# A change to a kernel

A Trainium2 kernel in Tile. Each change is traced through the code before it is run; then its result is given, and at the end why.

## The inputs

From the reference program:

~~~python
D_MODEL = 1024
BATCH = 1
SEQ = 1024
DEPTH = 1
GRID_W = 64
CTX_LEN = 256
N_HEADS = 8
HEAD_DIM = 64
ATTN_W = N_HEADS * HEAD_DIM
WIN_ROWS_MAX = 8
WIN_COLS = 16
FOURIER_GROUPS = 4
FOURIER_GROUP_DIM = 64
FOURIER_W = FOURIER_GROUPS * FOURIER_GROUP_DIM
CONV_W = 256
CONV_K = 31
N_BRANCHES = 3
NORM_EPS = 1e-6
IN_SIZES = (ATTN_W,) * 4 + (FOURIER_W,) * 2 + (CONV_W,) * 3 + (D_MODEL,) * N_BRANCHES
IN_W = sum(IN_SIZES)
kernel_name = 'hybrid_natten_fourier_conformer_prefix_block'
_drawn_inputs = setup_inputs
def setup_inputs(seed: int = 0) -> dict:
    key = jax.random.key(seed)
    ks = jax.random.split(key, 20)
    def nrm(k, shape, s):
        return jax.random.normal(k, shape, jnp.float32) * s
    return {
        'x': nrm(ks[0], (BATCH, SEQ, D_MODEL), 1.0),
        'c': nrm(ks[1], (BATCH, D_MODEL), 1.0),
        'ctx': nrm(ks[2], (BATCH, CTX_LEN, D_MODEL), 1.0),
        'c_ctx': nrm(ks[3], (D_MODEL,), 1.0),
        'w_mod': nrm(ks[4], (DEPTH, D_MODEL, 3 * D_MODEL), 0.5 * D_MODEL ** -0.5),
        'b_mod': nrm(ks[5], (DEPTH, 3 * D_MODEL), 0.01),
        'g_pre': 1.0 + nrm(ks[6], (DEPTH, D_MODEL), 0.02),
        'g_post': 1.0 + nrm(ks[7], (DEPTH, D_MODEL), 0.02),
        'w_in': nrm(ks[8], (DEPTH, D_MODEL, IN_W), D_MODEL ** -0.5),
        'rpb': nrm(ks[9], (DEPTH, N_HEADS, 2 * WIN_ROWS_MAX - 1, 2 * WIN_COLS - 1), 0.5),
        'w_four': nrm(ks[10], (DEPTH, FOURIER_W, FOURIER_W), FOURIER_W ** -0.5),
        'conv_dw': nrm(ks[11], (DEPTH, CONV_K, CONV_W), CONV_K ** -0.5),
        'conv_db': nrm(ks[12], (DEPTH, CONV_W), 0.01),
        'conv_ln_g': 1.0 + nrm(ks[13], (DEPTH, CONV_W), 0.02),
        'conv_ln_b': nrm(ks[14], (DEPTH, CONV_W), 0.01),
        'w_pw': nrm(ks[15], (DEPTH, CONV_W, CONV_W), CONV_W ** -0.5),
        'p_attn': nrm(ks[16], (DEPTH, ATTN_W, D_MODEL), ATTN_W ** -0.5),
        'p_four': nrm(ks[17], (DEPTH, FOURIER_W, D_MODEL), FOURIER_W ** -0.5),
        'p_conv': nrm(ks[18], (DEPTH, CONV_W, D_MODEL), CONV_W ** -0.5),
        'w_out': nrm(ks[19], (DEPTH, D_MODEL, D_MODEL), D_MODEL ** -0.5),
    }
def setup_inputs(seed=0):
    import zlib
    import numpy as np
    out = dict(_drawn_inputs(seed))
    spreads = {}
    factors = {'b_mod': 5.172,
     'g_pre': 6.523,
     'g_post': 25.982,
     'rpb': 5.323,
     'conv_db': 50.985,
     'conv_ln_g': 39.654,
     'conv_ln_b': 64.0}
    for name, (base, spread) in spreads.items():
        noise = np.random.default_rng([zlib.crc32(name.encode()), seed]).standard_normal(out[name].shape)
        drawn = base * np.exp(spread * noise) if base else spread * noise
        out[name] = jnp.asarray(drawn.astype(out[name].dtype))
    for name, factor in factors.items():
        out[name] = (out[name] * factor).astype(out[name].dtype)
    return out
~~~

## The kernel

This version passes the check below. Parts that the changes do not touch are left out, as marked.

~~~python
import math
from contextlib import ExitStack
import numpy as np
import concourse.bass as bass
import concourse.tile as tile
from concourse import mybir
from concourse._compat import with_exitstack
from concourse.masks import make_identity
F32 = mybir.dt.float32
F32R = mybir.dt.float32r
BF16 = mybir.dt.bfloat16
AF = mybir.ActivationFunctionType
ALU = mybir.AluOpType
PSUM = bass.MemoryType.PSUM
DRAM = bass.MemoryType.DRAM
P = 128
D = 1024
T = 1024
TC = 256
KT = D // P
EPS = 1e-6
NEG = -1.0e30
GW = 64
ROWS = T // GW
CONV_K = 31
PADL = CONV_K // 2
RPB_R0 = 5
RPB_ROWS = 26
RPB_PITCH = 32
# ... lines 30 to 32 left out
COL_BSH, COL_BSC, COL_GPRE, COL_C, COL_DB, COL_LG, COL_LB, COL_DW = 0, 8, 16, 24, 32, 34, 36, 38
NCOL = COL_DW + 2 * CONV_K
def dap(ap, offset, dims):
    return bass.AP(tensor=ap.tensor, offset=ap.offset + offset, ap=dims)
def f32(ap):
    return ap.bitcast(F32)
@with_exitstack
def block_kernel(ctx: ExitStack, tc: tile.TileContext, x, ctxt, cvec, cctx, wmodt, wgate,
                 rows2, cols, w_in, rpbp, w_four, w_pw, pst, w_out, masks, bdc, bds, dcos, dsin, out):
    nc = tc.nc
    pe, act, dve, pool, sp = nc.tensor, nc.scalar, nc.vector, nc.gpsimd, nc.sync
    def after(later, earlier):
        tc.add_manual_dep(later.ins, earlier.ins.name,
                          mybir.DependencyInfo(mybir.DependencyClass.NoSync, mybir.DependencyReason.DATA),
                          reason="issue order")
    def pools(stack, **kw):
        return stack.enter_context(tc.tile_pool(reuse_waits="tile", **kw))
    dpool = ctx.enter_context(tc.tile_pool(name="dpool", bufs=1, space=DRAM))
    vd = dpool.tile([T + TC, D], F32, name="vd")
    fcd = dpool.tile([8, P, T], F32, name="fcd")
    thd = dpool.tile([16, P, T], F32, name="thd")
    rsd = dpool.tile([1, T], F32, name="rsd")
    cst = ctx.enter_context(tc.tile_pool(name="cst", bufs=1))
    wp = ctx.enter_context(tc.tile_pool(name="wp", bufs=2))
    hstack = ctx.enter_context(ExitStack())
    hp = pools(hstack, name="hp", bufs=1)
    colt = cst.tile([P, NCOL], F32, name="colt")
    sp.dma_start(colt, cols)
    ident = cst.tile([P, P], F32, name="ident")
    make_identity(nc, ident)
    mhalf = cst.tile([P, 1], F32, name="mhalf")
    pool.memset(mhalf, -0.5)
    ones = cst.tile([P, P], F32, name="ones")
    pool.memset(ones, 1.0)
    hb = cst.tile([P, 4], F32, name="hb")
    dve.tensor_scalar(out=hb, in0=colt[:, COL_LG:COL_LG + 4], scalar1=0.5, scalar2=None, op0=ALU.mult)
    hh = [hp.tile([P, T], F32R, tag=f"hh{k}", name=f"hh{k}") for k in range(KT)]
    hl = [hp.tile([P, T], F32R, tag=f"hl{k}", name=f"hl{k}") for k in range(KT)]
    def split(src, hi, lo, lo_eng=None):
        return act.copy(hi, src), (lo_eng or pool).tensor_tensor(out=lo, in0=src, in1=f32(hi), op=ALU.subtract)
    wq = []
    held = []
    state = {"raw": 0, "spl": 0}
    def wreq(ap, k, n, parts=1):
        wq.append([ap, k, n, None, None, None, parts])
        return len(wq) - 1
    def emit_raw(i):
        while state["raw"] <= min(i, len(wq) - 1):
            e = wq[state["raw"]]
            t = wp.tile([P, e[1], e[2]], F32, tag="raw", bufs=2, name=f"raw{state['raw']}")
            sp.dma_start(t, e[0])
            e[3] = t
            state["raw"] += 1
    def emit_split(i):
        while state["spl"] <= min(i, len(wq) - 1):
# ... lines 88 to 93 left out
            e[4] = wp.tile([P, e[1], e[2]], F32R, tag="whi", name=f"whi{j}")
            e[5] = wp.tile([P, e[1], e[2]], F32R, tag="wlo", name=f"wlo{j}")
            for i in range(e[6]):
                ks = slice(i * e[1] // e[6], (i + 1) * e[1] // e[6])
                ops = split(e[3][:, ks], e[4][:, ks], e[5][:, ks])
                for op, prev in zip(ops, held):
                    after(op, prev)
            state["spl"] += 1
    def wget(i):
        emit_split(i)
        emit_raw(i + 1)
        emit_split(i + 1)
        emit_raw(i + 2)
        return wq[i][4], wq[i][5]
    def wcol(c0, parts=1):
        return wreq(w_in[:, c0:c0 + P].rearrange("(k p) c -> p k c", p=P), KT, P, parts)
    def mm3(ps, wh, wl, mh, ml, start, stop, **kw):
        pe.matmul(ps, wh, mh, start=start, stop=False, **kw)
        pe.matmul(ps, wh, ml, start=False, stop=False, **kw)
        pe.matmul(ps, wl, mh, start=False, stop=stop, **kw)
    def tokens_half(pm, wh, wl, half):
        ps = pm.tile([P, 512], F32, tag="m", name="ps")
        s = slice(half * 512, half * 512 + 512)
        for k in range(KT):
            mm3(ps, wh[:, k], wl[:, k], hh[k][:, s], hl[k][:, s], k == 0, k == KT - 1)
            if k % 2 == 1 and k < KT - 1:
                yield None
        yield ps
    def run(gen):
        ps = None
        for v in gen:
            if v is not None:
                ps = v
        return ps
# ... lines 128 to 133 left out
    def silu_row(src, tag):
        r = pz.tile([P, D], F32, tag="wmod", name=f"sr_{tag}", bufs=NB)[0:1]
        sp.dma_start(r, src)
        b = p0.tile([P, D], F32, name=f"sb_{tag}")
        for h in range(2):
            s = slice(h * 512, h * 512 + 512)
            ps = pst0.tile([P, 512], F32, tag="tp", name="ps")
            pe.matmul(ps, ones[0:1, :], r[:, s], start=True, stop=True)
            act.activation(b[:, s], ps, AF.Tanh, scale=0.5)
            dve.scalar_tensor_tensor(out=b[:, s], in0=b[:, s], scalar=1.0, in1=ps, op0=ALU.add, op1=ALU.mult)
        return b
    wts = {}
    def load_mod(kt):
        wts[kt] = []
        for s in range(2):
            t = pz.tile([P, D], F32, tag="wmod", name="wt", bufs=NB)
            sp.dma_start(t, wmodt[s * D + kt * P:s * D + (kt + 1) * P, :])
            wts[kt].append(t)
    def modulation(kt, row, av, sv):
        wt = wts[kt]
        jk = pz.tile([P, D], F32, tag="junk", name="jk", bufs=1)
        m = pz.tile([P, 1], F32, tag="mm", name="m")
# ... lines 156 to 164 left out
    def normed(src, i, pl, jp, jtag):
        xt = pl.tile([P, D], F32, name=f"x{i}")
        sp.dma_start(xt, src[i * P:(i + 1) * P, :])
        jk = jp.tile([P, D], F32, tag=jtag, name="sq", bufs=1)
        ss = pl.tile([P, 1], F32, tag="ss", name="ss", bufs=3)
        act.activation(jk, xt, AF.Square, accum_out=ss)
        ms = pl.tile([P, 1], F32, tag="ms", name="ms", bufs=3)
        dve.tensor_scalar(out=ms, in0=ss, scalar1=1.0 / D, scalar2=EPS, op0=ALU.mult, op1=ALU.add)
        rs = pl.tile([P, 1], F32, tag="rs", name="rs", bufs=3)
        pool.tensor_tensor(out=rs, in0=ms, in1=mhalf, op=ALU.pow)
        dve.tensor_scalar(out=xt, in0=xt, scalar1=rs, scalar2=None, op0=ALU.mult)
        return xt
    av = cst.tile([P, KT], F32, name="av")
    sv = cst.tile([P, KT], F32, name="sv")
    avc = cst.tile([P, KT], F32, name="avc")
    svc = cst.tile([P, KT], F32, name="svc")
    NB, LAG = 12, 3
# ... lines 182 to 187 left out
    c_ps = [[ps0.tile([P, 512], F32, name=f"c{c}_{h}") for h in range(2)] for c in range(3)]
    def w0_part(k):
        wr = pz.tile([P, 384], F32, tag="w0r", name="wr", bufs=3)
        sp.dma_start(wr, w_in[k * P:(k + 1) * P, CA0:CA0 + 384])
        w0[k] = [pz.tile([P, 384], F32R, tag=f"w0{x}", name=f"w0{x}", bufs=3) for x in "hl"]
        split(wr, *w0[k])
    def h_part(k, h):
        tp = pst0.tile([P, 512], F32, tag="tp", name="tp")
        for i in range(4):
            pe.transpose(tp[:, i * P:(i + 1) * P], xts[h * 4 + i][:, k * P:(k + 1) * P], ident)
        h32 = pz.tile([P, 512], F32, tag="h32", name="h32")
        s = slice(h * 512, h * 512 + 512)
        act.activation(h32, tp, AF.Identity, scale=av[:, k:k + 1], bias=sv[:, k:k + 1])
        return split(h32, hh[k][:, s], hl[k][:, s])
    def c_part(k, h):
        s = slice(h * 512, h * 512 + 512)
        for c in range(3):
            mm3(c_ps[c][h], w0[k][0][:, c * P:(c + 1) * P], w0[k][1][:, c * P:(c + 1) * P],
                hh[k][:, s], hl[k][:, s], k == 0, k == KT - 1)
# ... lines 207 to 210 left out
    for k in range(KT):
        if k + 1 < KT:
            load_mod(k + 1)
            w0_part(k + 1)
            mods.append(modulation(k + 1, crow, av, sv)[1])
        if k == 0:
            c_part(0, 0)
# ... lines 218 to 231 left out
    def wv(ch, kk):
        return wreq(w_in[kk * 512:(kk + 1) * 512, V0 + ch * 256:V0 + ch * 256 + 256]
                    .rearrange("(k p) c -> p k c", p=P), 4, 256, 2)
    def wdft(m, ch):
        return wreq(m[:, ch * 256:(ch + 1) * 256].rearrange("(k p) c -> p k c", p=P), 4, 256)
# ... lines 237 to 269 left out
    for b, d in [(1, 6)] + [(0, d) for d in range(0, 8, 2)]:
        pairs.append((b, d, [wcol((SA0, SF0)[b] + (d + i) * P, 0) for i in range(2)]))
    for d in range(8):
        i_p[d] = wreq(pst[:, d * P:(d + 1) * P].rearrange("(k p) c -> p k c", p=P), KT, P)
# ... lines 274 to 280 left out
    u = [cv.tile([P, T + CONV_K - 1], F32, name=f"u{c}") for c in range(2)]
    cacc = [cva.tile([P, T], F32, name=f"cacc{c}") for c in range(2)]
    for c in range(2):
        pool.memset(u[c][:, 0:PADL], 0.0)
        pool.memset(u[c][:, PADL + T:], 0.0)
    def glu(c, h, ca, cb):
        th = gt.tile([P, 512], F32, tag="gth", name="th")
        act.activation(th, cb, AF.Tanh, scale=0.5)
        s = slice(PADL + h * 512, PADL + h * 512 + 512)
        dve.scalar_tensor_tensor(out=u[c][:, s], in0=th, scalar=1.0, in1=ca, op0=ALU.add, op1=ALU.mult)
    dwt = cst.tile([P, 2 * CONV_K], F32, name="dwt")
    dve.tensor_scalar(out=dwt, in0=colt[:, COL_DW:COL_DW + 2 * CONV_K], scalar1=0.5, scalar2=None, op0=ALU.mult)
    def conv_gen(c):
        for k in range(CONV_K):
            w = dwt[:, c * CONV_K + k:c * CONV_K + k + 1]
            if k == 0:
                dve.tensor_scalar(out=cacc[c], in0=u[c][:, 0:T], scalar1=w,
                                  scalar2=colt[:, COL_DB + c:COL_DB + c + 1], op0=ALU.mult, op1=ALU.add)
            else:
                tc.keep_in_program_order(dve.scalar_tensor_tensor(
                    out=cacc[c], in0=u[c][:, k:k + T], scalar=w, in1=cacc[c], op0=ALU.mult, op1=ALU.add))
            yield
    for h in range(2):
        glu(0, h, c_ps[0][h], c_ps[2][h])
    ca1 = [cv.tile([P, 512], F32, name=f"ca1{h}") for h in range(2)]
# ... lines 306 to 308 left out
    def conv_all():
        for c in range(2):
            yield from conv_gen(c)
    conv = conv_all()
    def taps(n):
        for _ in range(n):
            next(conv, None)
# ... lines 316 to 318 left out
    held = []
    fx = ExitStack()
    kcp = pools(fx, name="kcp", bufs=1)
    kctx = [kcp.tile([P, 2, TC], F32R, name=f"kctx{p}") for p in range(4)]
    bx = ExitStack()
    hcp = pools(bx, name="hcp", bufs=1)
    ch_ = [hcp.tile([P, TC], F32R, name=f"ch{k}") for k in range(KT)]
    cl_ = [hcp.tile([P, TC], F32R, name=f"cl{k}") for k in range(KT)]
    yf = [hcp.tile([P, T], F32, name=f"yf{m}") for m in range(2)]
    fa = pools(bx, name="fa", bufs=1)
    uts = [fa.tile([P, T], F32, tag=f"fold{c}", name=f"ut{c}") for c in range(2)]
# ... lines 330 to 332 left out
    def put_k(dst, ps, s):
        for h_, (a, b) in enumerate(((0, 64), (64, 0))):
            act.activation(dst[a:a + 64, h_, s], ps[a:a + 64], AF.Copy, scale=0.125)
            dve.scalar_tensor_tensor(out=dst[b:b + 64, h_, s], in0=ps[a:a + 64], scalar=0.125,
                                     in1=f32(dst[a:a + 64, h_, s]), op0=ALU.mult, op1=ALU.subtract)
    def gate_tile(wi, pmx, tmp, pre, post):
        wh, wl = wget(wi)
        for h in range(2):
            for ps in tokens_half(pmx, wh, wl, h):
                if ps is None:
                    yield
            th = tmp.tile([P, 512], F32, tag="gth", name="th")
            act.activation(th, ps, AF.Tanh, scale=0.5)
            dve.scalar_tensor_tensor(out=th, in0=th, scalar=1.0, in1=ps, op0=ALU.add, op1=ALU.mult)
            s = slice(h * 512, h * 512 + 512)
            pool.tensor_tensor(out=post(s), in0=pre(s), in1=th, op=ALU.mult)
            yield
    def col_tile(wi, use):
        wh, wl = wget(wi)
        for h in range(2):
            for v in tokens_half(pm, wh, wl, h):
                if v is not None:
                    use(h, v)
                yield
    def value_part(ch, wi, tiles):
        wh, wl = wget(i_v[ch][wi])
        for t in range(10):
# ... lines 360 to 368 left out
            if wi == 1 and t % 2 == 1:
                for i in range(2):
                    vs = hb2["p"].tile([P, 2, 4, 64], F32R, tag="vs", name="vs")
                    psv = tiles[t // 2][:, i].rearrange("p (a b c) -> p a b c", a=2, b=2)
                    act.copy(vs[:, :, 0:4:3], psv)
                    dve.tensor_tensor(out=vs[:, :, 1:3], in0=psv, in1=f32(vs[:, :, 0:4:3]), op=ALU.subtract)
                    sp.dma_start(vd[(t - 1 + i) * P:(t + i) * P, ch * 512:(ch + 1) * 512],
                                 f32(vs.rearrange("p a b c -> p (a b c)")))
    def context_keys(p):
        wh, wl = wget(i_kc[p])
        ps = pm.tile([P, 256], F32, tag="m", name="ps")
        for k in range(KT):
            mm3(ps, wh[:, k], wl[:, k], ch_[k], cl_[k], k == 0, k == KT - 1)
            if k == 3:
                yield
        put_k(kctx[p], ps, slice(0, TC))
        yield
    def dft_part(ch, i, eo):
        wh, wl = wget(i_dft[ch][i])
        eo.append(pm.tile([P, 2, 256], F32, tag="m", name="eo"))
# ... lines 389 to 395 left out
        for m in range(2):
            pse, pso = eo[0][:, m], eo[1][:, m]
            es = b2.tile([P, 256], F32, tag="es", name="es")
            act.activation(es[:, 0:256:2], pse[:, 0:256:2], AF.Identity, bias=edge[m][:, 0:1])
            act.activation(es[:, 1:256:2], pse[:, 1:256:2], AF.Identity, bias=edge[m][:, 2:3])
            b = ch * 256
            dve.tensor_tensor(out=yf[m][:, b:b + 256], in0=es, in1=pso, op=ALU.subtract)
            if ch == 0:
                dve.tensor_tensor(out=yf[m][:, T - 1:T - 256:-1], in0=es[:, 1:], in1=pso[:, 1:], op=ALU.add)
            else:
                dve.tensor_tensor(out=yf[m][:, T - 256:T - 512:-1], in0=es, in1=pso, op=ALU.add)
                pool.tensor_copy(yf[m][:, 512:513], edge[m][:, 1:2])
    def put_th(row):
        def use(h, v):
            th = gt.tile([P, 512], F32, tag="gth", name="th")
            act.activation(th, v, AF.Tanh, scale=0.5)
            sp.dma_start(thd[row][:, h * 512:h * 512 + 512], th)
        return use
    hb2 = {}
    def main_b():
        for c in range(2):
            yield from col_tile(i_uf[c], lambda h, v: act.copy(uts[c][:, h * 512:h * 512 + 512], v))
        yield from col_tile(i_cb1, lambda h, v: glu(1, h, ca1[h], v))
        for ch in range(2):
            tiles = [pm.tile([P, 2, 256], F32, tag="m", name="ps") for _ in range(5)]
# ... lines 421 to 430 left out
        for m in range(2):
            yield from gate_tile(i_gf[m], pm, gt, lambda s: yf[m][:, s], lambda s: yf[m][:, s])
            sp.dma_start(fcd[4 + m], yf[m])
    main = main_b()
    tap = {"rate": 0.0, "acc": 0.0}
    def adv(n):
        for _ in range(n):
            next(main, None)
            tap["acc"] += tap["rate"]
            while tap["acc"] >= 1.0:
                tap["acc"] -= 1.0
                taps(1)
# ... lines 443 to 447 left out
    for k in range(KT):
        adv(1)
        tp = pt_.tile([P, 256], F32, tag="t", name="tp")
        for i in range(2):
            pe.transpose(tp[:, i * P:(i + 1) * P], cts[i][:, k * P:(k + 1) * P], ident)
        h32 = cz.tile([P, 256], F32, tag="h32", name="h32")
        act.activation(h32, tp, AF.Identity, scale=avc[:, k:k + 1], bias=svc[:, k:k + 1])
        split(h32, ch_[k], cl_[k])
    cxs.close()
    tap["rate"] = 0.7
# ... lines 458 to 461 left out
    def half_load(src, shape, tag, bp, b2, rtag=None):
        r = b2.tile(shape, F32, tag=rtag or f"cr{tag}", name=f"r_{tag}", bufs=2 if rtag else 1)
        sp.dma_start(r, src)
        hi = bp.tile(shape, F32R, name=f"h_{tag}")
        lo = bp.tile(shape, F32R, name=f"l_{tag}")
        split(r, hi, lo)
        return hi, lo
    wfh, wfl = half_load(w_four.rearrange("(k p) c -> p k c", p=P), [P, 2, 256], "wf", bp, b2)
    bch, bcl = half_load(bdc, [P, P], "bc", bp, b2)
    bsh, bsl = half_load(bds, [P, P], "bs", bp, b2)
    ef, of, alt = [], [], []
    def fold(c):
        ut = uts[c]
        e32 = b2.tile([P, 512], F32, tag="e32", name="e32", bufs=1)
        o32 = b2.tile([P, 512], F32, tag="o32", name="o32", bufs=1)
        rev = ut[:, T - 1:512:-1]
        dve.tensor_tensor(out=e32[:, 1:], in0=ut[:, 1:512], in1=rev, op=ALU.add)
        dve.tensor_tensor(out=o32[:, 1:], in0=ut[:, 1:512], in1=rev, op=ALU.subtract)
        pool.tensor_copy(e32[:, 0:1], ut[:, 0:1])
        pool.memset(o32[:, 0:1], 0.0)
        eh, el = bp.tile([P, 512], F32R, name=f"eh{c}"), bp.tile([P, 512], F32R, name=f"el{c}")
        oh, ol = bp.tile([P, 512], F32R, name=f"oh{c}"), bp.tile([P, 512], F32R, name=f"ol{c}")
        split(e32, eh, el)
        split(o32, oh, ol)
        ef.append((eh, el))
        of.append((oh, ol))
    def fold_alt(c):
        ut = uts[c]
        df = b2.tile([P, 512], F32, tag="e32", name="df", bufs=1)
        a32 = b2.tile([P, 2], F32, tag="a32", name="a32")
        pool.tensor_copy(a32[:, 0:1], ut[:, 512:513])
        dve.tensor_tensor(out=df, in0=ut[:, 0:T:2], in1=ut[:, 1:T:2], op=ALU.subtract)
        dve.tensor_reduce(out=a32[:, 1:2], in_=df, axis=mybir.AxisListType.X, op=ALU.add)
        ah, al = bp.tile([P, 2], F32R, name=f"ah{c}"), bp.tile([P, 2], F32R, name=f"al{c}")
        split(a32, ah, al)
        alt.append((ah, al))
    fold(0)
    adv(2)
# ... lines 500 to 502 left out
    for si, (bh_, bl_) in enumerate(((bch, bcl), (bsh, bsl))):
        for k in range(2):
            ps = pt_.tile([P, 256], F32, tag="t", name="ps")
            mm3(ps, bh_, bl_, wfh[:, k], wfl[:, k], True, True)
            hi = fa.tile([P, 256], F32R, name=f"wch{si}{k}")
            lo = fa.tile([P, 256], F32R, name=f"wcl{si}{k}")
            split(ps, hi, lo, dve)
            wch[si][k] = (hi, lo)
            adv(2)
    ae = []
    for si, (f, nm) in enumerate(((ef, "a"), (of, "b"))):
        fh = fa.tile([P, 4, 256], F32R, tag="fold0" if si else "foldbh", name=f"{nm}h")
        fl = fa.tile([P, 4, 256], F32R, tag="fold1" if si else "foldbl", name=f"{nm}l")
        for n in range(4):
            ps = pt_.tile([P, 256], F32, tag="t", name="ps")
            for k in range(2):
                mm3(ps, f[k][0][:, n * P:(n + 1) * P], f[k][1][:, n * P:(n + 1) * P],
                    wch[si][k][0], wch[si][k][1], k == 0, k == 1)
            split(ps, fh[:, n], fl[:, n], dve)
            if si == 0 and n > 1:
                fold_alt(n - 2)
            adv(2)
        ae.append((fh, fl))
    edge = []
    for m in range(2):
        ps = pt_.tile([P, 2], F32, tag="t", name="ps")
# ... lines 529 to 531 left out
        ed = bp.tile([P, 3], F32, name=f"ed{m}")
        act.copy(ed[:, 0:2], ps)
        act.activation(ed[:, 2:3], ps[:, 0:1], AF.Copy, scale=-1.0)
        edge.append(ed)
        adv(2)
    for _ in main:
# ... lines 538 to 546 left out
    at = ExitStack()
# ... lines 548 to 553 left out
    WJ = (24, 32, 32, 24)
    CJ = (0, 8, 24, 40)
    MJ = (0, 1, 1, 2)
    mk = a1.tile([P, 6, 384], BF16, name="mk")
    pool.dma_start(mk, masks)
    kv = {}
    def k_tile(p):
        kst = a1.tile([P, 2, T], F32R, tag="kst", name="kst", bufs=2)
        wh, wl = wget(i_k[p])
        for h in range(2):
            for v in tokens_half(pm, wh, wl, h):
                if v is not None:
                    put_k(kst, v, slice(h * 512, h * 512 + 512))
                yield
        kv[p] = [kst, [], None]
    def q_tile(p):
        wh, wl = wget(i_q[p])
        for h in range(2):
            qd = a1.tile([P, 2, 2, 4, P], F32R, tag="qd", name="qd", bufs=3)
            for v in tokens_half(pm, wh, wl, h):
# ... lines 574 to 576 left out
                for h_, (a, b) in enumerate(((0, 64), (64, 0))):
                    src = v[a:a + 64].rearrange("p (r j c) -> p j r c", r=8, j=4)
                    def dst(q0, hl_):
                        return qd[q0:q0 + 64, hl_, h_, :, ::-1].rearrange("p j (r c) -> p j r c", r=8)
                    act.copy(dst(a, 0), src)
                    act.copy(dst(b, 0), src)
                    dve.tensor_tensor(out=dst(a, 1), in0=src, in1=f32(dst(a, 0)), op=ALU.subtract)
                    dve.tensor_tensor(out=dst(b, 1), in0=src, in1=f32(dst(a, 0)), op=ALU.subtract)
                yield
            kv[p][1].append(qd)
        vc = a1.tile([P, 2, 256], F32R, tag="vc", name="vc", bufs=2)
        sp.dma_start(f32(vc), vd[T:T + TC, p * 256:(p + 1) * 256].rearrange("(b p) e -> p b e", p=P))
# ... lines 589 to 592 left out
    def main_l():
        yield from k_tile(0)
        yield from q_tile(0)
        yield from col_tile(i_s[3][1], put_th(11))
        for m in range(2):
            yield from gate_tile(i_gc[m], pm, gt, lambda s: yc[m][:, s], lambda s: yc[m][:, s])
            sp.dma_start(fcd[6 + m], yc[m])
        yield from k_tile(1)
# ... lines 601 to 605 left out
    o32_ = bp.tile([P, P], F32, name="o32_")
    pool.memset(o32_, 1.0 / 256.0)
    omat = bp.tile([P, P], F32R, name="omat")
    act.copy(omat, o32_)
    yc = [bp.tile([P, T], F32, name=f"yc{m}") for m in range(2)]
    vs8 = bp.tile([P, 8], F32, name="vs8")
    halves = [slice(h * 512, h * 512 + 512) for h in range(2)]
    def split_ln(src):
        hi = b2.tile([P, 512], F32R, tag="lnh", name="hi", bufs=4)
        lo = b2.tile([P, 512], F32R, tag="lnl", name="lo", bufs=4)
        split(src, hi, lo)
        return hi, lo
    cs = [[split_ln(cacc[c][:, s]) for c in range(2)] for s in halves]
    sqs = [[], []]
    for h, s in enumerate(halves):
        adv(2)
        mean = pt_.tile([P, 512], F32, tag="sw", name="mean")
# ... lines 623 to 625 left out
        for c in range(2):
            dve.tensor_tensor(out=cacc[c][:, s], in0=cacc[c][:, s], in1=mean, op=ALU.subtract)
            t = b2.tile([P, 512], F32, tag="lnq", name="t")
            act.activation(t, cacc[c][:, s], AF.Square)
            sqs[h].append(split_ln(t))
    for h in range(2):
        adv(4)
        pv_ = psc.tile([P, 4, 2], F32, tag="sc", name="pv_")
# ... lines 634 to 639 left out
    rs8 = bp.tile([P, 8], F32, name="rs8")
    pool.tensor_tensor(out=rs8, in0=vs8, in1=mhalf[:, 0:1].to_broadcast([P, 8]), op=ALU.pow)
    sp.dma_start(rsd.rearrange("o (t p) -> p (o t)", p=P), rs8)
    rsb = bp.tile([P, T], F32, name="rsb")
# ... lines 644 to 646 left out
    for h, s in enumerate(halves):
        zz.append([])
        for c in range(2):
            z = cacc[c][:, s]
            dve.tensor_tensor(out=z, in0=z, in1=rsb[:, s], op=ALU.mult)
            th = b2.tile([P, 512], F32, tag="lnt", name="th")
            act.activation(th, z, AF.Tanh, scale=hb[:, c:c + 1], bias=hb[:, 2 + c:3 + c])
            dve.tensor_scalar(out=z, in0=z, scalar1=colt[:, COL_LG + c:COL_LG + c + 1],
                              scalar2=colt[:, COL_LB + c:COL_LB + c + 1], op0=ALU.mult, op1=ALU.add)
            dve.scalar_tensor_tensor(out=z, in0=th, scalar=1.0, in1=z, op0=ALU.add, op1=ALU.mult)
            zz[h].append(split_ln(z))
    for h, s in enumerate(halves):
        adv(4)
        for m in range(2):
            ms = slice(m * P, (m + 1) * P)
            ps = psw.tile([P, 512], F32, tag="sw", name="ps")
# ... lines 663 to 665 left out
    for _ in main:
# ... lines 667 to 671 left out
    attn = [aop.tile([P, T], F32, tag="attn", name="attn0", bufs=2)]
    a2 = pools(at, name="a2", bufs=2)
    def s_tile(d):
        wh, wl = wget(i_s[d][2])
        for h in range(2):
            for v in tokens_half(pm, wh, wl, h):
                if v is not None:
                    th = a2.tile([P, 512], F32, tag="gth", name="th")
                    act.activation(th, v, AF.Tanh, scale=0.5)
                    sp.dma_start(thd[d][:, h * 512:h * 512 + 512], th)
                yield
    th3 = []
    def ga_tile(p):
        if p == 3:
            wh, wl = wget(i_ga[p])
            for h in range(2):
# ... lines 688 to 690 left out
                th = a2.tile([P, 512], F32, tag="th3", name="th3")
                act.activation(th, ps, AF.Tanh, scale=0.5)
                dve.scalar_tensor_tensor(out=th, in0=th, scalar=1.0, in1=ps, op0=ALU.add, op1=ALU.mult)
                th3.append(th)
                yield
            return
        yield from gate_tile(i_ga[p], pm, a2, lambda s: attn[p][:, s], lambda s: attn[p][:, s])
        sp.dma_start(fcd[p], attn[p])
    FILL = {"k": k_tile, "q": q_tile, "s": s_tile, "g": ga_tile}
    raws = {}
    def bias_base(p, a):
        for h_ in range(2):
            for ty, dc in ((0, 0), (1, -8)):
                t = a1.tile([P, 12, 32], F32, tag="braw", name="braw", bufs=5)
                dr = 0 if a == 0 else -4
                off = (2 * p + h_) * RPB_ROWS * RPB_PITCH + (RPB_R0 + dr) * RPB_PITCH + dc
                sp.dma_start(t.rearrange("p a b -> p (a b)"),
                             dap(rpbp, off, [[RPB_PITCH, 8], [1, 16], [1, 384]]))
                raws[(p, a, h_, ty)] = t
    live = {}
    def scores(p, a, j, h_):
        kst, qds, vc = kv[p]
        W, C = WJ[j], CJ[j]
        n = 12 * W
        r0 = 4 * a
        if h_ == 0:
            vt = a2.tile([P, 3, 256], F32R, tag="vt", name="vt", bufs=2)
# ... lines 718 to 722 left out
            live["sc"] = psc.tile([P, 2, 256], F32, tag="sc", name="pcs")
        pcs = live["sc"][:, h_]
        bias = a2.tile([P, 12, W], F32, tag="bias", name="bias")
        m_ = a * 3 + MJ[j]
        pool.tensor_tensor(out=bias, in0=raws[(p, a, h_, 0 if j == 0 else 1)][:, :, 0:W],
                           in1=mk[:, m_, 0:n].rearrange("p (r w) -> p r w", w=W), op=ALU.add)
        pw_ = psw.tile([P, n], F32, tag="sw", name="pw_")
# ... lines 730 to 736 left out
        mx = a2.tile([P, 2], F32, tag="mx", name="mx", bufs=3)
        dve.tensor_reduce(out=mx[:, 0:1], in_=pcs, axis=mybir.AxisListType.X, op=ALU.max)
        sb_ = a2.tile([P, n], F32, tag="sb", name="sb_")
        dve.tensor_tensor_reduce(out=sb_, in0=pw_, in1=bias.rearrange("p r w -> p (r w)"), scale=1.0,
                                 scalar=mx[:, 0:1], op0=ALU.add, op1=ALU.max, accum_out=mx[:, 1:2])
        nm = a2.tile([P, 1], F32, tag="nm", name="nm", bufs=3)
        dve.tensor_scalar(out=nm, in0=mx[:, 1:2], scalar1=-1.0, scalar2=None, op0=ALU.mult)
        pr = a2.tile([P, n + TC], F32, tag="pr", name="pr", bufs=3)
        sums = a2.tile([P, 2], F32, tag="sums", name="sums", bufs=3)
        act.activation(pr[:, n:n + TC], pcs, AF.Exp, bias=nm, accum_out=sums[:, 1:2])
        act.activation(pr[:, 0:n], sb_, AF.Exp, bias=nm, accum_out=sums[:, 0:1])
        rc = a2.tile([P, 1], F32, tag="rc", name="rc", bufs=3)
        dve.tensor_tensor(out=rc, in0=sums[:, 0:1], in1=sums[:, 1:2], op=ALU.add)
        dve.reciprocal(rc, rc)
        dve.tensor_scalar(out=pr, in0=pr, scalar1=rc, scalar2=None, op0=ALU.mult)
        live["pr", p, a, j, h_] = pr
    def turn(p, a, j, h_):
        W = WJ[j]
        n, kw = 12 * W, 4 * W
        pr = live.pop(("pr", p, a, j, h_))
        tp = ppt.tile([P, 8, P], F32, tag="tp", name="tp")
# ... lines 758 to 760 left out
        pt = a2.tile([P, 5, 2, P], F32R, tag="pt", name="pt")
        for (q, b0, b1) in (((P, 0, 5),) if W == 32 else ((kw, 0, 3), (P, 3, 5))):
            act.copy(pt[0:q, b0:b1, 0], tp[0:q, b0:b1])
            dve.tensor_tensor(out=pt[0:q, b0:b1, 1], in0=tp[0:q, b0:b1], in1=f32(pt[0:q, b0:b1, 0]),
                              op=ALU.subtract)
        live["pt", p, a, j, h_] = pt
    def weighted(p, a, j, h_):
# ... lines 768 to 770 left out
        if h_ == 0:
            live["pv"] = ppv.tile([P, 2, 2, P], F32, tag="pv", name="pv")
            live["t"] = (a2.tile([P, 256], F32, tag="pvs", name="s_"), a2.tile([P, 256], F32, tag="pvt", name="t_"))
# ... lines 774 to 784 left out
        dst = attn[p].rearrange("p (r c) -> p r c", c=GW)[:, 8 * a:8 * a + 8, 16 * j:16 * j + 16]
        pool.tensor_tensor(out=dst, in0=t_[:, 0:P][:, ::-1].rearrange("p (r c) -> p r c", c=16),
                           in1=t_[:, P:2 * P][:, ::-1].rearrange("p (r c) -> p r c", c=16), op=ALU.add)
    bias_base(0, 0)
    def fill_pair(p):
        for what in plan[p]:
            yield from FILL[what[0]](int(what[1]))
    units = [(p, a, j, h_) for p in range(4) for a in range(2) for j in range(4) for h_ in range(2)]
    cur, left = iter(()), 0
    for i, (p, a, j, h_) in enumerate(units):
        n = i % 16
        if n == 0:
            for _ in cur:
                pass
            cur, left = fill_pair(p), 8 * len(plan[p])
            if p > 0:
                attn.append(aop.tile([P, T], F32, tag="attn", name=f"attn{p}", bufs=2))
        if j == 0 and h_ == 0:
            nx = (p, 1) if a == 0 else (p + 1, 0)
            if nx[0] < 4:
                bias_base(*nx)
        share = -(-left // (16 - n))
        left -= share
        def fill(m):
            for _ in range(m):
                next(cur, None)
        scores(p, a, j, h_)
        fill(share // 2)
        if i >= 2:
            weighted(*units[i - 2])
        if i >= 1:
            turn(*units[i - 1])
        fill(share - share // 2)
    for _ in cur:
        pass
    last = s_tile(7)
    next(last)
    weighted(*units[-2])
    turn(*units[-1])
    for _ in range(3):
        next(last)
    weighted(*units[-1])
    for h in range(2):
        s = slice(h * 512, h * 512 + 512)
        pool.tensor_tensor(out=attn[3][:, s], in0=attn[3][:, s], in1=th3[h], op=ALU.mult)
    sp.dma_start(fcd[3], attn[3])
    for _ in last:
        pass
    at.close()
    fx.close()
    ao_stack.close()
    ms_ = ExitStack()
    mp = pools(ms_, name="mp", bufs=1, side="right")
    mg = [mp.tile([P, T], F32, name=f"mg{d}") for d in range(8)]
    ds = ExitStack()
    gp = pools(ds, name="gp", bufs=1)
    d2 = pools(ds, name="d2", bufs=10)
    pm = pools(ds, name="pmd", bufs=8, space=PSUM)
    def tmp(name):
        return d2.tile([P, 512], F32, tag="tmp", name=name)
    def slot(i, name):
        return gp.tile([P, T], F32R, tag=f"g{i}", name=name)
    H = (slice(0, 512), slice(512, 1024))
    tsum = {n: [slot(4 * i + j, f"t{n}{j}") for j in range(4)] for i, n in enumerate((2, 3, 4))}
    bop = {(1, 1): [(hh[k][:, H[0]], hl[k][:, H[0]]) for k in range(4)],
           (2, 1): [(hh[4 + k][:, H[0]], hl[4 + k][:, H[0]]) for k in range(4)],
           (2, 2): [(hh[4 + k][:, H[1]], hl[4 + k][:, H[1]]) for k in range(4)],
           1: [(hh[k][:, H[1]], hl[k][:, H[1]]) for k in range(4)]}
    for n in (2, 3, 4):
        bop[n] = [(tsum[n][k // 2][:, H[k % 2]], tsum[n][2 + k // 2][:, H[k % 2]]) for k in range(4)]
    def h_sums(k):
        (b11, l11), (b12, l12), (b21, l21), (b22, l22) = (
            [f32(v) for v in bop[i][k]] for i in ((1, 1), 1, (2, 1), (2, 2)))
        t1, t2, t3 = tmp("t1"), tmp("t2"), tmp("t3")
        def chain(eng, t, steps):
            for i0, i1, o in steps:
                eng.tensor_tensor(out=t, in0=i0, in1=i1, op=o)
        chain(dve, t1, ((b12, b11, ALU.subtract), (t1, l12, ALU.add), (t1, l11, ALU.subtract)))
        chain(pool, t3, ((b22, b12, ALU.subtract), (t3, l22, ALU.add), (t3, l12, ALU.subtract)))
        chain(dve, t2, ((b22, t1, ALU.subtract), (t2, l22, ALU.add)))
        split(t2, *bop[2][k], dve)
        def late():
            split(t3, *bop[3][k], dve)
            chain(pool, t2, ((b21, t2, ALU.subtract), (t2, l21, ALU.add)))
        return late, lambda: split(t2, *bop[4][k], dve), lambda: split(t1, *bop[1][k], dve)
    ops = {}
    def wtile(nm):
        return [wp.tile([P, KT, P], F32R, tag=t, name=nm) for t in ("whi", "wlo")]
    def put(n, name, src, hl_, j):
        dst = [v[:, 4 * j:4 * j + 4] for v in hl_]
        split(src, *dst, dve)
        ops[n, name] = dst
    def blocks(n):
        r0, r1 = (wq[i][3] for i in pairs[n][2])
        return r0[:, 0:4], r0[:, 4:8], r1[:, 0:4], r1[:, 4:8]
    def prep_a(n):
        emit_raw(pairs[n][2][1])
        a11, a12, _, _ = blocks(n)
        c0 = wtile(f"c0{n}")
        put(n, "a11", a11, c0, 0)
        put(n, "a12", a12, c0, 1)
    def wsum(i0, i1, op, name, eng):
        t = tmp(name).rearrange("p (k c) -> p k c", k=4)
        eng.tensor_tensor(out=t, in0=i0, in1=i1, op=op)
        return t
    def prep_b(n):
        a11, a12, a21, a22 = blocks(n)
        s1 = wsum(a21, a22, ALU.add, "s1", pool if n else dve)
        s2 = wsum(s1, a11, ALU.subtract, "s2", pool if n else dve)
        c1 = [slot(12 + i, f"c1{n}").rearrange("p (k c) -> p k c", k=8) for i in range(2)]
        put(n, "s1", s1, c1, 0)
        put(n, "s2", s2, c1, 1)
        ops[n] = s2
    def prep_c(n):
        a11, a12, a21, _ = blocks(n)
        s3 = wsum(a11, a21, ALU.subtract, "s3", pool if n else dve)
        s4 = wsum(a12, ops[n], ALU.subtract, "s4", pool if n else dve)
        c2 = wtile(f"c2{n}")
        put(n, "s3", s3, c2, 0)
        put(n, "s4", s4, c2, 1)
    def prep_d(n):
        c3 = slot(14, f"c3{n}").rearrange("p (k c) -> p k c", k=8)
        c3 = c3[:, 0:4], c3[:, 4:8]
        put(n, "a22", blocks(n)[3], c3, 0)
        emit_raw(pairs[n][2][1] + 2)
    def product(ps, n, a, b, start):
        ah, al = ops[n, a]
        for k in range(4):
            mm3(ps, ah[:, k], al[:, k], *bop[b][k], start and k == 0, k == 3, skip_group_check=True)
    def bank(name):
        return pm.tile([P, 512], F32, tag="m", name=name)
    def snap(ps, eng, name):
        t = tmp(name)
        if eng is act:
            act.copy(t, ps)
        else:
            dve.tensor_copy(t, ps)
        return t
    def emit_th(row, h, src):
        th = tmp("th")
        act.activation(th, src, AF.Tanh, scale=0.5)
        sp.dma_start(row[:, H[h]], th)
    def emit_gate(n, i, h, src):
        b, d, _ = pairs[n]
        s = H[h]
        if b == 0:
            act.activation(mg[d + i][:, s], src, AF.Tanh, scale=0.5)
        else:
            emit_th(thd[8 + d + i], h, src)
    def add(eng, a, b, name):
        t = tmp(name)
        eng.tensor_tensor(out=t, in0=a, in1=b, op=ALU.add)
        return t
    px = {}
    def step(n, what):
        if what == "p1":
            px[n, "x"] = bank("x")
            product(px[n, "x"], n, "a11", (1, 1), True)
            px[n, "s1"] = snap(px[n, "x"], act, "s1")
        elif what == "p2":
            y = bank("y")
            product(y, n, "a12", (2, 1), True)
            emit_gate(n, 0, 0, add(dve, px[n, "s1"], y, "c11"))
        elif what == "p5":
            px[n, "z"] = bank("z")
            product(px[n, "z"], n, "s1", 1, True)
            px[n, "s5"] = snap(px[n, "z"], act, "s5")
        elif what == "p6":
            product(px[n, "x"], n, "s2", 2, False)
            px[n, "s2"] = snap(px[n, "x"], dve, "u2")
        elif what == "p7":
            product(px[n, "x"], n, "s3", 3, False)
            u3 = snap(px[n, "x"], dve, "u3")
            emit_gate(n, 1, 1, add(pool, u3, px[n, "s5"], "c22"))
        elif what == "p3":
            product(px[n, "z"], n, "s4", (2, 2), False)
            emit_gate(n, 0, 1, add(dve, px[n, "s2"], px[n, "z"], "c12"))
        elif what == "p3z":
            px[n, "y3"] = bank("y3")
            product(px[n, "y3"], n, "s4", (2, 2), True)
        elif what == "p3e":
            v = add(pool, px[n, "s2"], px[n, "s5"], "u4")
            emit_gate(n, 0, 1, add(dve, v, px[n, "y3"], "c12"))
        elif what == "p4":
            product(px[n, "x"], n, "a22", 4, False)
            emit_gate(n, 1, 0, px[n, "x"])
    allman = ExitStack()
    allman.enter_context(tc.manual_schedule(engines={
        mybir.EngineType.PE, mybir.EngineType.Activation, mybir.EngineType.DVE, mybir.EngineType.Pool}))
    def reg(i, h):
        emit_th(thd[12 + i], h, run(tokens_half(pm, *wf[i], h)))
    wf = [wget(w) for w in i_f]
    sums = [h_sums(0)]
    reg(0, 1)
    sums.append(h_sums(1))
    sums[0][0]()
    reg(1, 1)
    sums.append(h_sums(2))
    sums[1][0]()
    sums[0][1]()
    sums[0][2]()
    reg(0, 0)
    prep_a(0)
    sums.append(h_sums(3))
    sums[1][2]()
    sums[2][0]()
    sums[1][1]()
    sums[2][2]()
    reg(1, 0)
    sums[3][2]()
    prep_b(0)
    prep_c(0)
    sums[3][0]()
    sums[2][1]()
    prep_d(0)
    sums[3][1]()
    order = [0, 1, 2, 3, 4, 5, 6, 7, 8, 9, 10, 11, 12, 13, 14, 15]
    gh, gl = [], []
    def stack_in(k):
        gh.append(slot(order[2 * k], f"gh{k}"))
        gl.append(slot(order[2 * k + 1], f"gl{k}"))
        for s in H:
            t = tmp("gin")
            sp.dma_start(t, fcd[k][:, s])
            split(t, gh[k][:, s], gl[k][:, s], dve)
    NP = len(pairs)
    def go(n, *what):
        for w in what:
            step(n, w)
    go(0, "p1", "p2", "p3z")
    prep_a(1)
    go(0, "p5", "p6")
    go(1, "p1")
    prep_b(1)
    go(0, "p7", "p3e")
    prep_c(1)
    go(1, "p2")
    go(0, "p4")
    prep_d(1)
    for n in range(1, NP):
        more = n + 1 < NP
        if n > 1:
            go(n, "p1", "p2")
        if more:
            prep_a(n + 1)
        else:
            emit_split(i_p[0])
        go(n, "p6", "p5")
        if more:
            prep_b(n + 1)
        go(n, "p7")
        if not more:
            stack_in(0)
            stack_in(1)
        go(n, "p3")
        if more:
            prep_c(n + 1)
        else:
            stack_in(2)
            stack_in(3)
        go(n, "p4")
        if more:
            prep_d(n + 1)
    for k in range(4, 8):
        stack_in(k)
    mh = [hp.tile([P, T], F32R, tag=f"hh{k}", name=f"mh{k}") for k in range(KT)]
    ml = [hp.tile([P, T], F32R, tag=f"hl{k}", name=f"ml{k}") for k in range(KT)]
    def project(d):
        wh, wl = wget(i_p[d])
        th = {}
        for h in range(2):
            for b in (1, 2):
                th[b, h] = tmp("th")
                sp.dma_start(th[b, h], thd[d + 8 * (b == 1)][:, H[h]])
        for h in range(2):
            s = H[h]
            th[0, h] = mg[d][:, s]
            for b, (k0, k1) in enumerate(((0, 4), (4, 6), (6, 8))):
                ps = bank("ps")
                for k in range(k0, k1):
                    mm3(ps, wh[:, k], wl[:, k], gh[k][:, s], gl[k][:, s], k == k0, k == k1 - 1)
                t = th[b, h]
                dve.scalar_tensor_tensor(out=t, in0=t, scalar=1.0, in1=ps, op0=ALU.add, op1=ALU.mult)
                if b > 0:
                    pool.tensor_tensor(out=mg[d][:, s], in0=mg[d][:, s], in1=t, op=ALU.add)
            done.append((d, s))
            if len(done) > 1:
                split_merged()
    def split_merged():
        d, s = done.pop(0)
        split(mg[d][:, s], mh[d][:, s], ml[d][:, s], dve)
    done = []
    for d in range(8):
        project(d)
    split_merged()
    allman.close()
    ds.close()
    fs = ExitStack()
    op = pools(fs, name="op", bufs=1)
    o2 = pools(fs, name="o2", bufs=2)
    pso = pools(fs, name="pso", bufs=1, space=PSUM)
    p1 = [pso.tile([P, 512], F32, name=f"po{t}") for t in range(8)]
    woh = op.tile([P, KT, 512], F32R, name="woh")
    wol = op.tile([P, KT, 512], F32R, name="wol")
    for k in range(KT):
# ... lines 1090 to 1093 left out
        r = o2.tile([P, 512], F32, tag="wor", name="r")
        sp.dma_start(r, w_out[k * P:(k + 1) * P, 512:1024])
        split(r, woh[:, k], wol[:, k], dve)
    csil = cst.tile([P, KT], F32, name="csil")
    cth = cst.tile([P, KT], F32, name="cth")
    act.activation(cth, colt[:, COL_C:COL_C + KT], AF.Tanh, scale=0.5)
    dve.scalar_tensor_tensor(out=csil, in0=cth, scalar=1.0, in1=colt[:, COL_C:COL_C + KT], op0=ALU.add, op1=ALU.mult)
    gacc = op.tile([P, D], F32, name="gacc")
    for k in range(KT):
        gw = o2.tile([P, D], F32, tag="xo", name="gw")
# ... lines 1104 to 1109 left out
    for i in range(2):
        t = o2.tile([P, D], F32, tag="xo", name="grow")
        sp.dma_start(t, dap(rows2, i * D, [[0, P], [1, D]]))
        grow.append(t)
    ggb = op.tile([P, D], F32, name="ggb")
    ys, s1 = [], []
    for t in range(8):
        y = op.tile([P, 512], F32, name=f"y{t}")
        dve.tensor_copy(y, p1[t])
        sq = o2.tile([P, 512], F32, tag="osq", name="sq")
        ss = o2.tile([P, 2], F32, name=f"ss{t}", bufs=1)
        act.activation(sq, y, AF.Square, accum_out=ss[:, 0:1])
        ys.append(y)
        s1.append(ss)
    for h in range(2):
        s = slice(h * 512, h * 512 + 512)
        ps = pso.tile([P, 512], F32, name=f"po{6 + h}")
        pe.matmul(ps, ones, gacc[:, s], start=True, stop=True)
        dve.scalar_tensor_tensor(out=ggb[:, s], in0=ps, scalar=0.5, in1=grow[0][:, s], op0=ALU.mult, op1=ALU.add)
        pool.tensor_tensor(out=ggb[:, s], in0=ggb[:, s], in1=grow[1][:, s], op=ALU.mult)
    for t in range(8):
        pool.tensor_tensor(out=ys[t], in0=ys[t], in1=ggb[:, 0:512], op=ALU.mult)
    for t in range(8):
        ts_ = slice(t * P, (t + 1) * P)
        xt = o2.tile([P, D], F32, tag="xo", name="xt")
        sp.dma_start(xt, x[ts_, :])
        ps = pso.tile([P, 512], F32, name=f"po{t}")
        for k in range(KT):
            mm3(ps, mh[k][:, ts_], ml[k][:, ts_], woh[:, k], wol[:, k], k == 0, k == KT - 1)
        sq = o2.tile([P, 512], F32, tag="osq", name="sq")
        act.activation(sq, ps, AF.Square, accum_out=s1[t][:, 1:2])
        v = o2.tile([P, 1], F32, tag="ov", name="v")
        dve.tensor_tensor(out=v, in0=s1[t][:, 0:1], in1=s1[t][:, 1:2], op=ALU.add)
        dve.tensor_scalar(out=v, in0=v, scalar1=1.0 / D, scalar2=16.0 * EPS, op0=ALU.mult, op1=ALU.add)
        rs = o2.tile([P, 1], F32, tag="or", name="rs")
        pool.tensor_tensor(out=rs, in0=v, in1=mhalf, op=ALU.pow)
        yg = o2.tile([P, 512], F32, tag="yg", name="yg")
        dve.tensor_tensor(out=yg, in0=ps, in1=ggb[:, 512:], op=ALU.mult)
        o = o2.tile([P, D], F32, tag="oo", name="o")
# ... lines 1149 to 1155 left out
def _masks():
    m = np.full((P, 6, 384), NEG, np.float32)
    for a in range(2):
        for jt, (j, W, C) in enumerate(((0, 24, 0), (1, 32, 8), (3, 24, 40))):
            v = m[:, a * 3 + jt, :12 * W].reshape(8, 16, 12, W)
            for r in range(8):
                rs = min(max(8 * a + r - 4, 0), ROWS - 8) - 4 * a
                for c in range(16):
                    cs = min(max(16 * j + c - 8, 0), GW - 16) - C
                    v[7 - r, 15 - c, rs:rs + 8, cs:cs + 16] = 0.0
    return m
def _constants():
    n = np.arange(512)
    ph = 2.0 * np.pi * ((n[:, None] * n[None, :]) % 1024) / 1024.0
    d = np.arange(64)
    pd = 2.0 * np.pi * ((d[:, None] * d[None, :]) % 64) / 64.0
    bc, bs = np.zeros((P, P)), np.zeros((P, P))
    for i in range(2):
        s = slice(64 * i, 64 * i + 64)
        bc[s, s], bs[s, s] = np.cos(pd) / 256.0, np.sin(pd) / 256.0
    return [a.astype(np.float32) for a in (bc, bs, np.cos(ph), np.sin(ph))]
def kernel(**inputs):
# ... lines 1178 to 1180 left out
    def col(v, n):
        return v.reshape(n, P).T
# ... lines 1183 to 1200 left out
    for name, a in arrays.items():
        a = np.ascontiguousarray(a)
        feed[f"in_{name}_dram"] = a
        aps.append(nc.dram_tensor(f"in_{name}_dram", a.shape, mybir.dt.from_np(a.dtype), kind="ExternalInput").ap())
    o = nc.dram_tensor("out_0_dram", (T, D), F32, kind="ExternalOutput").ap()
# ... lines 1206 to 1210 left out
~~~

## The check

Each version is built for the chip and then run in the instruction-level simulator with its race detector on. The run must end, and the outputs must be finite and agree with the reference within bounds. A version can fail by a data race, a semaphore race, a deadlock, NaN or inf, wrong values, a read of memory that it has not written, or a refusal by the build. The simulator fills memory that was never written with NaN and refuses most reads of bytes that still belong to an earlier tile. Tile gives a tile its slot at its first write; tiles of one tag take their slots in the order in which the code first writes them, while other ready work may be reordered; a deadlock over slots is found when the kernel is built.

## Change 1, to the kernel above

~~~diff
--- before.py
+++ after.py
@@ -838,7 +838,7 @@
     mg = [mp.tile([P, T], F32, name=f"mg{d}") for d in range(8)]
     ds = ExitStack()
     gp = pools(ds, name="gp", bufs=1)
-    d2 = pools(ds, name="d2", bufs=10)
+    d2 = pools(ds, name="d2", bufs=8)
     pm = pools(ds, name="pmd", bufs=8, space=PSUM)
     def tmp(name):
         return d2.tile([P, 512], F32, tag="tmp", name=name)
@@ -852,21 +852,28 @@
            1: [(hh[k][:, H[1]], hl[k][:, H[1]]) for k in range(4)]}
     for n in (2, 3, 4):
         bop[n] = [(tsum[n][k // 2][:, H[k % 2]], tsum[n][2 + k // 2][:, H[k % 2]]) for k in range(4)]
+    ts = {}
+    def chain(eng, t, steps):
+        for i0, i1, o in steps:
+            eng.tensor_tensor(out=t, in0=i0, in1=i1, op=o)
+    def parts(k):
+        return [[f32(v) for v in bop[i][k]] for i in ((1, 1), 1, (2, 1), (2, 2))]
     def h_sums(k):
-        (b11, l11), (b12, l12), (b21, l21), (b22, l22) = (
-            [f32(v) for v in bop[i][k]] for i in ((1, 1), 1, (2, 1), (2, 2)))
-        t1, t2, t3 = tmp("t1"), tmp("t2"), tmp("t3")
-        def chain(eng, t, steps):
-            for i0, i1, o in steps:
-                eng.tensor_tensor(out=t, in0=i0, in1=i1, op=o)
+        (b11, l11), (b12, l12), _, (b22, l22) = parts(k)
+        for n in (1, 2, 3):
+            i = 3 * k + n - 1
+            ts[n, k] = mg[7 - i // 2][:, H[i % 2]]
+        t1, t2, t3 = (ts[n, k] for n in (1, 2, 3))
         chain(dve, t1, ((b12, b11, ALU.subtract), (t1, l12, ALU.add), (t1, l11, ALU.subtract)))
         chain(pool, t3, ((b22, b12, ALU.subtract), (t3, l22, ALU.add), (t3, l12, ALU.subtract)))
         chain(dve, t2, ((b22, t1, ALU.subtract), (t2, l22, ALU.add)))
-        split(t2, *bop[2][k], dve)
-        def late():
-            split(t3, *bop[3][k], dve)
-            chain(pool, t2, ((b21, t2, ALU.subtract), (t2, l21, ALU.add)))
-        return late, lambda: split(t2, *bop[4][k], dve), lambda: split(t1, *bop[1][k], dve)
+    def h_last(k):
+        b21, l21 = parts(k)[2]
+        t2 = ts[4, k] = ts[2, k]
+        chain(pool, t2, ((b21, t2, ALU.subtract), (t2, l21, ALU.add)))
+    def h_split(n, *ks):
+        for k in ks:
+            split(ts[n, k], *bop[n][k], dve)
     ops = {}
     def wtile(nm):
         return [wp.tile([P, KT, P], F32R, tag=t, name=nm) for t in ("whi", "wlo")]
@@ -921,7 +928,7 @@
             dve.tensor_copy(t, ps)
         return t
     def emit_th(row, h, src):
-        th = tmp("th")
+        th = d2.tile([P, 512], F32, tag="th", name="th", bufs=2)
         act.activation(th, src, AF.Tanh, scale=0.5)
         sp.dma_start(row[:, H[h]], th)
     def emit_gate(n, i, h, src):
@@ -973,31 +980,34 @@
         mybir.EngineType.PE, mybir.EngineType.Activation, mybir.EngineType.DVE, mybir.EngineType.Pool}))
     def reg(i, h):
         emit_th(thd[12 + i], h, run(tokens_half(pm, *wf[i], h)))
+    h_sums(0)
     wf = [wget(w) for w in i_f]
-    sums = [h_sums(0)]
+    h_sums(1)
+    h_split(2, 0)
     reg(0, 1)
-    sums.append(h_sums(1))
-    sums[0][0]()
+    h_sums(2)
+    h_split(2, 1)
+    h_split(3, 0)
     reg(1, 1)
-    sums.append(h_sums(2))
-    sums[1][0]()
-    sums[0][1]()
-    sums[0][2]()
+    h_split(1, 0, 1)
+    h_last(0)
+    h_sums(3)
+    h_split(1, 2)
+    h_split(2, 2)
     reg(0, 0)
     prep_a(0)
-    sums.append(h_sums(3))
-    sums[1][2]()
-    sums[2][0]()
-    sums[1][1]()
-    sums[2][2]()
+    h_split(1, 3)
+    h_split(2, 3)
+    h_split(3, 1)
     reg(1, 0)
-    sums[3][2]()
     prep_b(0)
     prep_c(0)
-    sums[3][0]()
-    sums[2][1]()
+    h_last(1)
+    h_last(2)
+    h_last(3)
+    h_split(3, 2, 3)
     prep_d(0)
-    sums[3][1]()
+    h_split(4, 0, 1, 2, 3)
     order = [0, 1, 2, 3, 4, 5, 6, 7, 8, 9, 10, 11, 12, 13, 14, 15]
     gh, gl = [], []
     def stack_in(k):
~~~

### Trace

1. Hunks in order.
 - The `tmp` ring of `d2` goes from `bufs=10` to `bufs=8`.
 - `h_sums` no longer draws t1, t2, t3 from `tmp`. It uses half tiles of `mg`, recorded in `ts`, and `chain` and `parts` become outer helpers.
 - `late` and the lambdas become `h_last` (the Pool rewrite of t2) and `h_split` (act copy plus DVE subtract into `bop[n][k]`).
 - `emit_th` gets its own tag "th", `bufs=2`.
 - The opening sequence is reordered; `h_sums(0)` precedes `wf = [wget(w) ...]`.

2. Space. A `tmp` tile is 512 x 4 = 2048 B per partition. Before: 10 x 2048 = 20480 B. After: 8 x 2048 + 2 x 2048 = 20480 B. `mg` was already allocated in `mp`, so the total is equal.

3. The map `i = 3 * k + n - 1`, `mg[7 - i // 2][:, H[i % 2]]`.
 - k=0: i=0,1,2 gives mg[7] H0, mg[7] H1, mg[6] H0.
 - k=1: i=3,4,5 gives mg[6] H1, mg[5] H0, mg[5] H1.
 - k=2: i=6,7,8 gives mg[4] H0, mg[4] H1, mg[3] H0.
 - k=3: i=9,10,11 gives mg[3] H1, mg[2] H0, mg[2] H1.
 Twelve distinct halves, each [128, 512] F32, the old `tmp` shape. Index 2 is the lowest, so nothing falls out of range.

4. Does a gate write `mg` while a sum is live there? `emit_gate` writes `mg[d + i]` only for b == 0. `pairs[0]` is (1, 6), so its gates go to `thd`. The first gate in `mg` belongs to pair 1, d=0, and comes after `h_split(4, 0, 1, 2, 3)`, the last read of any sum. Pair 2 later overwrites mg[2] and mg[3], and the others follow. Each `mg` half gets a fresh tanh: steps (0,h0), (0,h1), (1,h1), (1,h0) for d = 0, 2, 4, 6 cover all eight tiles before `project` reads them.

5. Operands. `chain(dve, t1, ...)` first writes t1 from `b12` and `b11`, then works in place. t2 reads t1 after its third step, and t3 is written on Pool from hh/hl views. All are SBUF F32, legal on DVE and Pool. Both DVE inputs start at partition 0. `parts(k)` returns four pairs in the order (1,1), 1, (2,1), (2,2); `_` drops the third, and `parts(k)[2]` is the (2,1) pair that `h_last` needs. The names `ts`, `chain` and `parts` meet no other printed use in that scope; `parts` in `wreq` and `wcol` is a local parameter.

6. Is every sum split exactly once, before it is overwritten?
 - n=1: `h_split(1, 0, 1)`, `(1, 2)`, `(1, 3)`.
 - n=2: k=0 after `h_sums(1)`, k=1 after `h_sums(2)`, k=2 before `reg(0, 0)`, k=3 before `reg(1, 0)`.
 - n=3: k=0, then k=1, then `h_split(3, 2, 3)`.
 - n=4: all four at the end.
 `h_last(0)` follows `h_split(2, 0)`; `h_last(1)`, `(2)` and `(3)` stand after `prep_c(0)`, past all n=2 splits. `ts[4, k]` is set by `h_last` before `h_split(4, ...)`. No KeyError and no lost value.

7. The dangerous overwrite: `bop[1][k]` is hh[k] and hl[k] in H1, live input to `tokens_half` with half 1. `reg(0, 1)` and `reg(1, 1)` read all eight k there. Both stand before `h_split(1, 0, 1)`. `reg(0, 0)` and `reg(1, 0)` read only H0. Does `h_sums(3)`, now after that split, read damaged data? It reads hh[3] and hh[7]; the split wrote hh[0] and hh[1]. `h_split(1, 2)` comes after `h_sums(2)`, and `h_split(1, 3)` after `h_sums(3)`. `h_last` reads hh[4+k] H0, which no split touches. The arithmetic is the same operations in the same order per element.

8. Products against sums. `go(0, "p1", "p2", "p3z")` uses (1,1), (2,1) and (2,2), untouched. p5 reads `bop[1]`, p6 `bop[2]`, p7 `bop[3]`, p4 `bop[4]`, all written before the first `go`. The `slot` tags g0 to g11 of `tsum` are reused only by `stack_in` at the last pair; `prep_b` and `prep_d` use 12 to 14.

9. Do eight `tmp` slots suffice under manual order? Pair 0 and pair 1: s1 to s4 of `prep_b`/`prep_c` are consumed by their puts. Then p1 "s1", c11, s5, u2, then pair 1's "s1", `prep_b(1)` s1 and s2. At u3 the tiles still needed are s5, u2, pair 1's "s1" and its s2: with u3 five, with c22 six. At u4 and c12: pair 1's "s1", s2, s5, u2, u4, c12, at most six. At `prep_c(1)`: "s1", s2, s3, s4, four.

10. Strict rotation would be another matter: pair 1's "s1" is tile 9 of the tag, `prep_c(1)`'s s4 is tile 17, and c11, which reads tile 9, comes after it. The same count on the passing code, where `th` also drew from the tag, gives "s1" at x, then s1, s2, u3, c22, th, u4, c12, th, s3, and s4 at x+10, with ten buffers. Rotation would have stopped that one too, so slots must come from whichever are free, and the live count of step 9 decides.

11. Last pair: `stack_in(0)` and `(1)` make four gin tiles while u2 and s5 live for `p3`: s5 was last read by c22, u2 is pending. That is about five, plus a c22 waiting for its tanh, which precedes in the act order. `project` makes four th tiles per d, each consumed inside that d; eight slots hold two rounds. Tiles of one tag are first written in code order, so an early gin DMA cannot overtake an earlier tile.

12. Tag "th", two slots: written by act, read by one SP DMA to `thd`. The third act write waits for the first DMA, which needs only that tanh and a place on SP, an engine outside the manual list. No later compute instruction is needed to free the slot. Between DMA and reuse the release is a semaphore wait; the Trainium skill's DMA page makes completion semaphores the ordering that counts, and Tile emits them.

13. `mg` is now first written at `h_sums(0)`, much earlier, on bytes perhaps held by attention tiles until the `fcd[3]` DMA. Those accesses all stand earlier in code and do not depend on the new writes, so the slot wait costs time only. `h_sums(0)` before `wget` puts DVE and Pool work ahead of weight splits; the sums need only hh, hl and `mg`, not `wf`. `emit_split` is partly left out, but its call order relative to the raw tiles is unaltered.

14. Hazards: t1 to t2 on DVE, and Pool rewriting t2 after the act copy and DVE subtract have read it. These are tile accesses whose orders Tile derives from access history, halves included. PSUM use is unchanged: `bank` and `tokens_half` still take from eight `m` buffers, in the same relative order.

15. Weighing: no printed line yields a fault. The riskiest new access is the sums held in `mg`, closed by `h_split(4, 0, 1, 2, 3)` standing before any gate of pair 1, together with `reg(1, 1)` before `h_split(1, 0, 1)`. The residual risk is a slot deadlock from eight `tmp` or two `th` buffers; the live counts speak against it. The change is expected to pass.

Verdict before the run: it passes the check (chance of passing: 88 in 100).

### Result

The version passed the check.

## Why change 1 passed

A near version deadlocked:

~~~text
DeadlockException: Deadlock detected!
Tile raw47_7288 (needed by I-7289, InstDMACopy from kernel.py::83) is waiting for a slot of tag 'raw' of pool 'wp' (bufs=2); all of that tag's slots are held by raw45_7078, raw46_7080.
Tile t2_7124 (needed by I-7132, InstTensorTensor from kernel.py::858) is waiting for a slot of tag 'tmp' of pool 'd2' (bufs=8); all of that tag's slots are held by t1_7063, t1_7082, t1_7123, t2_7064, t2_7083, t3_7065, t3_7084, t3_7125.
If the tiles on a line above must be live at the same time, raise bufs= for their tag or give some of them another tag.
  line 1215, in kernel: with tile.TileContext(nc) as tc:
~~~

From that version to this one:

~~~diff
--- before.py
+++ after.py
@@ -862,5 +862,6 @@
         (b11, l11), (b12, l12), _, (b22, l22) = parts(k)
         for n in (1, 2, 3):
-            ts[n, k] = tmp(f"t{n}")
+            i = 3 * k + n - 1
+            ts[n, k] = mg[7 - i // 2][:, H[i % 2]]
         t1, t2, t3 = (ts[n, k] for n in (1, 2, 3))
         chain(dve, t1, ((b12, b11, ALU.subtract), (t1, l12, ALU.add), (t1, l11, ALU.subtract)))
~~~

The easiest place to break is the opening. `d2` has `bufs=8` for `tmp`, and the new order postpones the splits, so the sums stay live together. By `h_sums(2)` nine exist and none is finished: t1 of k=0 and k=1 waits for `h_split(1, 0, 1)`, t3 of k=0 for `h_split(3, 0)`, and each t2 for its `h_last` and `h_split(4, ...)`.

With `ts[n, k] = tmp(f"t{n}")`, the near version needed nine slots. Its message lists three t1, two t2 and three t3 as holders and t2_7124 as the waiter: the t2 of k=2, since `chain` first writes t1, then t3, then t2. The splits that would free slots stand later in the manual order. The raw47 line is likely a consequence of the same stall.

Here `ts[n, k] = mg[7 - i // 2][:, H[i % 2]]` puts the twelve sums in twelve distinct halves of mg[2] to mg[7], so they take no `tmp` slot. Borrowing `mg` is sound because every gate stands after the last read of any sum; `pairs[0]` is (1, 6), whose gates go to `thd`. The first gate in `mg` is pair 1's, in `go(1, "p2")`, after `h_split(4, 0, 1, 2, 3)`. The rule is in the message: tiles live at the same time need as many slots or another tag.

On a chip. No chip run of this version is shown, and a pass in the simulator leaves that open.

The trace in hindsight. The forecast was right. Steps 3, 4 and 6 decided it, with the live counts of step 9.

Step 8 is false in "reused only by `stack_in` at the last pair": `stack_in(4)` and `stack_in(5)` reuse g8 to g11 after the pair loop; harmless, as `p4` has read `bop[4]` by then. Step 11 is false in "u2 and s5 live for `p3`": `p3` reads u2 and the bank z; s5 ends with c22, so four gin tiles and u2 make five.

The build settles the open slot doubts: eight `tmp` and two `th` buffers suffice, and strict rotation, weighed in step 10, does not govern. Step 13's "perhaps held by attention tiles" was a guess, and `emit_split` is partly left out.

To carry over. When a reordering keeps temporaries alive longer and their ring shrinks, count the live tiles at each first write against `bufs`; where they move into a borrowed tile, check that its owner's first write comes after their last read.
